# A change to a kernel

A Trainium2 kernel in Tile. Each change is traced through the code before it is run; then its result is given, and at the end why.

## The inputs

From the reference program:

~~~python
D_MODEL = 1024
BATCH = 1
SEQ = 512
DEPTH = 1
CHUNK = 64
N_MEM = 256
EPS = 1e-6
ROPE_THETA = 10000.0
NEG = -1e30
A_HEADS = 4
A_DK = 64
A_DV = 2 * A_DK
A_QK_W = A_HEADS * 2 * A_DK
A_WIDTH = A_HEADS * A_DV
Q_BLOCK = 128
B_HEADS = 8
B_DH = 64
B_WIDTH = B_HEADS * B_DH
B_LEFT_CHUNKS = 8
B_MAX_REL = 256
X_HEADS = 4
X_DH = D_MODEL // X_HEADS
D_FF = -(-(8 * D_MODEL) // (3 * 256)) * 256
OFF_QA = 0
OFF_KA = OFF_QA + A_QK_W
OFF_VA = OFF_KA + A_QK_W
OFF_QB = OFF_VA + A_WIDTH
OFF_KB = OFF_QB + B_WIDTH
OFF_VB = OFF_KB + B_WIDTH
OFF_GA = OFF_VB + B_WIDTH
OFF_GB = OFF_GA + D_MODEL
IN_COLS = OFF_GB + D_MODEL
DEPTH_2 = 2
QBLOCK = 64
N_EVEN = (DEPTH_2 + 1) // 2
N_ODD = DEPTH_2 // 2
A_HEADS_2 = 8
A_HEAD_DIM = 64
A_WIDTH_2 = A_HEADS_2 * A_HEAD_DIM
IDX_HEADS = 16
IDX_DIM = 64
TOPK_MAX = 256
REL_BUCKETS = 32
REL_MAX_DIST = 128
B_GROUPS = 8
B_GROUP_DIM = 64
B_WIDTH_2 = B_GROUPS * B_GROUP_DIM
B_CHUNK = 128
C_HEADS = 8
C_KEY_DIM = 128
C_VAL_DIM = 128
D_FF_2 = 2816
def setup_inputs(seed=0):
    out = dict(first_inputs(seed))
    for name, value in second_inputs(seed + 1).items():
        if name != "x":
            out[name + "_2"] = value
    return out
def setup_inputs(seed=0):
    import zlib
    import numpy as np
    out = dict(_drawn_inputs(seed))
    spreads = {}
    factors = {'rel_bias': 5.01,
     'norm_cross_g': 4.871,
     'norm_mem_g': 3.845,
     'ab_idx_k_norm_2': 196.992,
     'ab_b_s_2': 57.557,
     'ffn_conv_b_2': 21.002,
     'norm_ffn_g': 4.368,
     'rel_bias_2': 11.158,
     'hgrn_lb_2': 6.696,
     'ab_gmlp_norm_2': 24.859,
     'c_out_norm_2': 17.11,
     'ffn_norm_2': 8.0}
    for name, (base, spread) in spreads.items():
        noise = np.random.default_rng([zlib.crc32(name.encode()), seed]).standard_normal(out[name].shape)
        drawn = base * np.exp(spread * noise) if base else spread * noise
        out[name] = __import__('jax').numpy.asarray(drawn.astype(out[name].dtype))
    for name, factor in factors.items():
        out[name] = (out[name] * factor).astype(out[name].dtype)
    return out
~~~

## The kernel

This version passes the check below. Parts that the changes do not touch are left out, as marked.

~~~python
import math
from contextlib import ExitStack, contextmanager
import numpy as np
import concourse.bass as bass
import concourse.tile as tile
from concourse import mybir
F32 = mybir.dt.float32
F32R = mybir.dt.float32r
BF = mybir.dt.bfloat16
U8 = mybir.dt.uint8
AF = mybir.ActivationFunctionType
ALU = mybir.AluOpType
AX = mybir.AxisListType
P = 128
T = 512
D = 1024
KT = 8
NM = 256
FF = 2816
FT = 22
EPS = 1e-6
NEG = -1e30
CUT = 64
UNITS = {"x": 9, "o": 16, "c": 5, "t": 4, "g": 21, "h": 8, "a": 9, "y": 10}
WBUFS = 2
ZBUFS = 3
RBUFS = 3
RATE = {"a": 7, "b": 5, "x": 3.5, "i": 1, "s": 1.6, "d": 2, "h": 4.5}
HEAD_EVERY = 5
LEAD0 = 16, 8
LEAD = 6, 10
WARM = 11
MTAG = ["g"] * 18 + ["y"] * 10 + ["h"] * 8 + ["a"] * 8
GB = "hhhhgggg"
QK_B = (1, 0), (0, 0), (1, 1), (1, 2), (0, 1), (0, 2), (1, 3), (0, 3)
UPTO = 99
DUMPS = {}
VEC_COLS = {}
def vec_layout():
    cols, at = {}, 0
    for name, n in (
        ("norm_mix_g", 8), ("norm_cross_g", 8), ("norm_mem_g", 8), ("norm_ffn_g", 8),
        ("norm_final_g", 8), ("mix0", 8), ("mix1", 8), ("ffn0", 8), ("ffn1", 8),
        ("final2", 8), ("lb0", 8), ("lb1", 8), ("subln", 1), ("c_out", 1), ("ikn", 1), ("gmlp", 4),
        ("cw00", 44), ("cw01", 44), ("cw02", 44), ("cb0", 44),
        ("cw10", 44), ("cw11", 44), ("cw12", 44), ("cb1", 44),
    ):
        cols[name] = at
        at += n
    return cols, at
VC, NV = vec_layout()
def groups(n, head):
    return [(0, head)] + [(a, 1) for a in range(head, n)]
class Kern:
    def __init__(self, tc, ctx, d):
        self.tc, self.nc, self.d = tc, tc.nc, d
        self.ahead, self.slow = [], True
        self.line, self.owed = [], 0
        ctxp = lambda **k: ctx.enter_context(tc.tile_pool(**k))
        self.cp = ctxp(name="const", bufs=1)
        self.wp = ctxp(name="wts", bufs=2)
        self.up = ctxp(name="unit", bufs=1)
        self.sp = ctxp(name="small", bufs=16)
        self.bp = ctxp(name="bias", bufs=4)
        self.pg = ctxp(name="pg", bufs=4, space=bass.MemoryType.PSUM)
        self.ps = ctxp(name="ps", bufs=2, space=bass.MemoryType.PSUM)
        self.pt = ctxp(name="pt", bufs=1, space=bass.MemoryType.PSUM)
        self.po = ctxp(name="po", bufs=1, space=bass.MemoryType.PSUM)
        self.dp = ctxp(name="scratch", bufs=1, space=bass.MemoryType.DRAM)
    def u(self, name, tag, dt=F32):
        return self.up.tile([P, T], dt, name=name, tag="u" + tag, bufs=UNITS[tag])
    def small(self, name, n=4, parts=P):
        return self.sp.tile([parts, n], F32, name=name, tag=f"s{n}")
    def col(self, name, k=0):
        c = VC[name] + k
        return self.vecs[:, c:c + 1]
    def load(self, src):
        raw = self.wp.tile([P, 1024], F32, name="wraw", tag="wraw", bufs=RBUFS)
        w = src.shape[1]
        self.wdma = self.nc.sync.dma_start(raw[:, :w], src).ins
        return raw
    def stream(self, src, eng=None):
        nc = self.nc
        eng = eng or nc.vector
        w = src.shape[2]
        for c in range(src.shape[0]):
            raw = self.ahead.pop(0) if self.ahead else self.load(src[c])
            hi = self.wp.tile([P, 1024], F32R, name="whi", tag="whi", bufs=WBUFS)
            lo = self.wp.tile([P, 1024], F32R, name="wlo", tag="wlo", bufs=WBUFS)
            with self.tc.high_priority():
                step = w // 2 if self.slow else w
                for a in range(0, w, step):
                    p = slice(a, a + step)
                    nc.scalar.copy(hi[:, p], raw[:, p])
                    eng.tensor_tensor(lo[:, p], raw[:, p], hi[:, p], op=ALU.subtract)
                self.slow = False
            yield hi, lo
    def blocks(self, src, eng):
        for hi, lo in self.stream(src, eng):
            for b in range(0, 1024, P):
                yield hi[:, b:b + P], lo[:, b:b + P]
    def mm3(self, out, w, x, start, stop):
        mm = self.nc.tensor.matmul
        mm(out, w[0], x[0], start=start, stop=False)
        mm(out, w[0], x[1], start=False, stop=False)
        return mm(out, w[1], x[0], start=False, stop=stop).ins
    def fm(self, src, xs, evac, first=0, head=1, eng=None):
        kt = len(xs)
        blk = self.blocks(src, eng)
        for n0, g in groups(src.shape[0] * 8 // kt, head):
            pss = []
            for k in range(kt):
                for n in range(g):
                    while xs[k] is None:
                        yield False
                    w = xs[k][0].shape[1]
                    if k == 0:
                        pss.append(self.pg.tile([P, T], F32, name="pg", tag="pg"))
                    self.mm = self.mm3(pss[n][:, :w], next(blk), xs[k], k == 0, k == kt - 1)
                    if k == kt - 1:
                        evac(first + n0 + n, pss[n])
                    yield True
    def tm512(self, src, xs, evac, eng=None):
        nt = xs[0][0].shape[1] // P
        pss = [None] * nt
        for c, (hi, lo) in enumerate(self.stream(src, eng)):
            for j in range(nt):
                if c == 0:
                    pss[j] = self.pg.tile([P, T], F32, name="pg", tag="pg")
                ts = slice(j * P, j * P + P)
                for k in range(2):
                    xh, xl = xs[2 * c + k]
                    s = slice(k * 512, k * 512 + 512)
                    self.mm = self.mm3(pss[j], (xh[:, ts], xl[:, ts]), (hi[:, s], lo[:, s]),
                                       c == 0 and k == 0, c == 3 and k == 1)
                    if c == 3 and k == 1:
                        evac(j, pss[j])
                    yield True
    def run(self, *gens):
        for g in gens:
            for ok in g:
                assert ok
    def lead(self, gen, n):
        for _ in range(n):
            assert next(gen)
        return self.tc.issue_after(self.mm)
    def fill(self, n):
        self.owed = min(self.owed + n, 40)
        while self.owed >= 1 and self.line:
            ok = next(self.line[0], None)
            if ok is None:
                self.line.pop(0)
            elif ok:
                self.owed -= 1
            else:
                return
        if not self.line:
            self.owed = 0
    def finish(self, gen=None):
        while self.line and (gen is None or gen in self.line):
            g = self.line.pop(0)
            self.run(g)
            if g is gen:
                return
    def split(self, src, name, scale=None, n=T, tag="o", tag2=None):
        nc = self.nc
        h = self.u(name + "h", tag, F32R)
        l = self.u(name + "l", tag2 or tag, F32R)
        if scale is None:
            nc.scalar.copy(h[:, :n], src)
            nc.vector.tensor_tensor(l[:, :n], src, h[:, :n], op=ALU.subtract)
        else:
            nc.scalar.activation(h[:, :n], src, AF.Copy if isinstance(scale, float) else AF.Identity, scale=scale)
            nc.vector.scalar_tensor_tensor(l[:, :n], src, scale, h[:, :n].bitcast(F32),
                                           op0=ALU.mult, op1=ALU.subtract)
        return h[:, :n], l[:, :n]
# ... lines 177 to 190 left out
    def token_mean(self, acc, n=T, div=D, parts=P, eps=EPS):
        nc = self.nc
        nt = n // P
        ps = self.pt.tile([P, T], F32, name="pst", tag="pt")
        for j in range(nt):
            nc.tensor.matmul(ps[:, j:j + 1], acc[:parts, j * P:j * P + P], self.ones[:parts, 0:1],
                             start=True, stop=True)
        ms = self.small("ms")
        nc.vector.tensor_scalar(ms[:, :nt], ps[:, :nt], 1.0 / div, eps, op0=ALU.mult, op1=ALU.add)
        return ms
    def norm(self, gen, acc):
        with self.lead(gen, LEAD[0]):
            rs = self.rsqrt(self.token_mean(acc))
        dg = self.diag(rs)
        with self.lead(gen, LEAD[1]):
            return rs, self.bcast(rs, dg=dg)
    def rsqrt(self, ms, n=4):
        rs = self.small("rs", ms.shape[1])
        self.rs = self.nc.gpsimd.tensor_tensor(rs[:, :n], ms[:, :n], self.mhalf[:, :n], op=ALU.pow).ins
        return rs
    def diag(self, rs, n=T):
        nc, nt = self.nc, n // P
        out, rest = [], rs
        with self.tc.high_priority():
            for i in range(2):
                r = self.sp.tile([P, 4], F32R, name="rsr", tag="r4")
# ... lines 217 to 226 left out
    def bcast(self, rs, n=T, dg=None):
        nc = self.nc
        ps = self.pt.tile([P, T], F32, name="psb", tag="pt")
        for i, t in enumerate(dg or self.diag(rs, n)):
            nc.tensor.matmul(ps[:, :n], self.onesr, t[:, :n], start=i == 0, stop=i == 1)
        out = self.u("rsb", "c")
        nc.scalar.copy(out[:, :n], ps[:, :n])
        return out
    def along(self, rs, n):
        ps = self.pt.tile([P, T], F32, name="psb", tag="pt")
        for j in range(n // P):
            self.nc.tensor.matmul(ps[:, j * P:j * P + P], rs[:, j:j + 1].to_broadcast([P, P]), self.ident,
                                  start=True, stop=True)
        return ps
    def consts(self):
        nc, d = self.nc, self.d
        self.vecs = self.cp.tile([P, NV + 1], F32, name="vecs")
        self.ident = self.cp.tile([P, P], F32, name="ident")
        self.identb = self.cp.tile([P, P], BF, name="identb")
        self.ones = self.cp.tile([P, P], F32, name="ones")
        self.onesr = self.cp.tile([P, P], F32R, name="onesr")
        self.mhalf = self.cp.tile([P, 32], F32, name="mhalf")
        self.corner = self.cp.tile([P, CUT], BF, name="corner")
        self.zq, self.zn = [[self.cp.tile([P, P], F32R, name=f"zq{a}{n}") for n in range(ZBUFS)] for a in range(2)], 0
# ... lines 251 to 254 left out
        ps = self.ps.tile([P, T], F32, name="warm", tag="ps")
        for _ in range(WARM):
# ... lines 257 to 262 left out
    def more_consts(self):
        nc, d = self.nc, self.d
        nc.sync.dma_start(self.ident, d["ident"])
        nc.sync.dma_start(self.vecs[:, 8:NV], d["vecs"][:, 8:])
        nc.vector.tensor_copy(self.identb, self.ident)
    def toeplitz(self, ext):
        dr = self.dp.tile([8, 32, 768], F32, name="ext_dram")
        for c, e in enumerate(ext):
            self.nc.gpsimd.dma_start(dr[:, :, c * 384:c * 384 + 384], e[:, None, :].to_broadcast([8, 32, 384]))
        def load(h, mask):
            bt = self.bp.tile([P, 512], F32, name="bt", tag="bt")
            for a in range(4):
                src = bass.AP(tensor=dr.tensor, offset=dr.offset + h * 32 * 768 + 255 - 32 * a,
                              ap=[[767, 32], [1, 512]])
                with self.tc.issue_after(self.rs):
                    self.nc.gpsimd.dma_start(bt[32 * a:32 * a + 32], src)
            if mask:
                self.nc.gpsimd.memset(bt[:CUT, 512 - CUT:], NEG)
            return bt
        return load
    def bias_attention(self, qT, kT, v, load, masks, out, rate, packed=False):
        nc = self.nc
        st = {}
        def step(p, i):
            W = P * (i + 1)
# ... lines 288 to 292 left out
            for a in range(2):
                h, r = 2 * p + a, slice(64 * a, 64 * a + 64)
                ps = self.ps.tile([P, T], F32, name="psc", tag="ps")
# ... lines 296 to 314 left out
            for a in range(2):
                pt = self.pt.tile([P, T], F32, name="ptr", tag="pt")
# ... lines 317 to 323 left out
            if i == 0:
                st[p, "po"] = self.po.tile([P, T], F32, name="po", tag="po")
# ... lines 326 to 333 left out
        self.pipeline([step(p, i) for p in range(4) for i in range(4)], rate, 2)
    def pipeline(self, steps, rate, every=1):
        live, steps, r = [], list(steps), 0
        while live or steps:
            with self.tc.issue_after(self.mm), self.tc.high_priority():
                live = [g for g in live if next(g, self) is not self]
                if steps and r % every == 0:
                    s = steps.pop(0)
                    if next(s, self) is not self:
                        live.append(s)
            r += 1
            self.fill(rate)
# ... lines 346 to 358 left out
    def pack_k(self, z, tag):
        lo, out = self.u("kl", tag, F32R), []
        for a in (0, 64):
            t = self.u("khh", tag, F32R)
            for b in (0, 64):
                self.nc.scalar.copy(t[b:b + 64], z[a:a + 64])
            self.nc.vector.tensor_tensor(lo[a:a + 64], z[a:a + 64], t[a:a + 64], op=ALU.subtract)
            out.append((t, lo))
        return out
    def pad_q(self, q, a, i):
        z = self.zq[a // 64][self.zn % (2 * ZBUFS) // 2]
        self.zn += 1
        self.nc.gpsimd.tensor_copy(z[a:a + 64], q[a:a + 64, i * P:i * P + P])
        return z
    def score(self, ps, q, k, w, i, W, last=True):
        q = q[:, i * P:i * P + P]
        self.nc.tensor.matmul(ps[:, :W], q, k[0][:, :W], start=True, stop=False)
        self.nc.tensor.matmul(ps[:, :W], q if w is None else w, k[1][:, :W], start=False, stop=last)
    def to_feature(self, o, name, scale=None, tag="y"):
        nc = self.nc
        pt = self.pt.tile([P, T], F32, name="ptf", tag="pt")
        for f in range(4):
            nc.tensor.transpose(pt[:, f * P:f * P + P], o[:, f * P:f * P + P], self.ident)
        return self.split(pt, name, scale, tag=tag)
    def gelu2(self, u, t):
        nc = self.nc
        nc.scalar.activation(t, u, AF.Square, scale=math.sqrt(0.044715))
        nc.vector.scalar_tensor_tensor(t, t, 1.0, u, op0=ALU.add, op1=ALU.mult)
        nc.scalar.activation(t, t, AF.Tanh, scale=math.sqrt(2.0 / math.pi))
        nc.vector.scalar_tensor_tensor(t, t, 1.0, u, op0=ALU.add, op1=ALU.mult)
    def dump(self, name, tiles):
        if name in DUMPS:
            for k, t in enumerate(tiles):
                self.nc.sync.dma_start(self.d["dump_" + name][k], t)
    def mix(self):
# ... lines 394 to 397 left out
        raw = self.wp.tile([P, 1024], F32, name="wraw", tag="wraw", bufs=RBUFS)
# ... lines 399 to 413 left out
        def rope(dst, pack):
            def evac(n, ps):
                r, sw = self.u("rope", "y"), self.u("sw", "t")
                with self.tc.high_priority():
                    for b in range(0, P, 32):
                        nc.scalar.copy(sw[b:b + 32], ps[b ^ 32:(b ^ 32) + 32])
                    nc.vector.tensor_tensor(r, ps, cos, op=ALU.mult)
                    nc.vector.tensor_tensor(sw, sw, sin, op=ALU.mult)
                    nc.vector.tensor_tensor(r, r, sw, op=ALU.add)
                    dst[2 * n:2 * n + 2] = pack(r)
            return evac
        def tok(dst, nm):
            def evac(j, ps):
                t = self.u(nm, "g")
                nc.scalar.activation(t, ps, AF.Identity, scale=rst[:, j:j + 1])
                dst[j] = t
            return evac
        va = [None] * 4
        first = self.tm512(w[8:12], op, tok(va, "va"))
# ... lines 433 to 443 left out
        lv = self.u("lv", "a")[:, :256]
        nc.sync.dma_start(lv, bass.AP(tensor=d["lam"].tensor, offset=d["lam"].offset, ap=[[0, P], [1, 256]]))
        lp = self.u("lp", "a")
        ls = self.cp.tile([P, 4], F32, name="ls")
# ... lines 448 to 456 left out
        g8 = self.cp.tile([P, 1], F32, name="g8")
# ... lines 458 to 468 left out
        def step(h, i):
            W = P * (i + 1)
# ... lines 471 to 478 left out
            for c in range(2):
                ps = self.ps.tile([P, T], F32, name="psa", tag="ps")
# ... lines 481 to 494 left out
            pt = self.pt.tile([P, T], F32, name="pta", tag="pt")
# ... lines 496 to 500 left out
            if i == 0:
                st[h, "po"] = self.po.tile([P, T], F32, name="poa", tag="po")
# ... lines 503 to 514 left out
        qb, kb, vb = [None] * 8, [None] * 8, [None] * 4
        def heads(n, ps):
            key, p = QK_B[n]
            z = self.u("zb", "t")
            nc.vector.tensor_tensor(z, ps, rsb if key else rs8, op=ALU.mult)
            if key:
                kb[2 * p:2 * p + 2] = self.pack_k(z, "g")
            else:
                qb[2 * p:2 * p + 2] = self.pack_q(z, "yy" if p == 0 else "hh")
        tg = {}
        def gate(which, tag):
            def evac(n, ps):
                z = self.u("zg", tag[n])
                nc.vector.tensor_tensor(z, ps, rsb, op=ALU.mult)
                nc.scalar.activation(z, z, AF.Tanh, scale=0.5)
                tg[which, n] = z
            return evac
        mo = [None] * KT
        def merge(which):
            def evac(n, ps):
                m = tg[which, n]
                nc.vector.scalar_tensor_tensor(m, m, 1.0, ps, op0=ALU.add, op1=ALU.mult)
                if which == "b":
                    (nc.vector if n > 2 else nc.gpsimd).tensor_tensor(m, m, tg["a", n], op=ALU.add)
                    mo[n] = self.split(m, "mo", 0.5)
            return evac
        ybh = [None] * 4
        qk = self.fm(w[16:24], op, heads)
        self.line = pairs[3:6] + [self.tm512(w[12:16], op, tok(vb, "vb"))] + pairs[6:] + [
            qk, self.fm(w[24:32], op, gate("a", "g" * 8))]
        self.pipeline([step(h, i) for h in range(4) for i in range(4)], RATE["a"])
# ... lines 546 to 551 left out
    def head_norm(self, o, nh):
        nc = self.nc
        r3 = lambda a: a.rearrange("p (h e) -> p h e", h=nh)
        sq = self.u("hsq", "a")
        ss = self.small("hss", 4)
        nc.scalar.activation(sq, o, AF.Square)
        nc.vector.tensor_reduce(ss[:, :nh], r3(sq), axis=AX.X, op=ALU.add)
        nc.vector.tensor_scalar(ss[:, :nh], ss[:, :nh], 1.0 / P, EPS, op0=ALU.mult, op1=ALU.add)
        rs = self.rsqrt(ss, nh)
        nc.vector.tensor_tensor(r3(o), r3(o), rs[:, :nh, None].to_broadcast([P, nh, P]), op=ALU.mult)
    def residual_steps(self, w, op, xs, head=4):
        out = [None] * KT
        def evac(n, ps):
            t = self.u("x", "x")
            self.nc.vector.tensor_tensor(t, ps, xs[n], op=ALU.add)
            out[n] = t
        return out, self.fm(w, op, evac, 0, head)
    def residual(self, w, op, xs, name, head=1):
        out, steps = self.residual_steps(w, op, xs, head)
        self.run(steps)
        self.dump(name, out)
        return out
    def cross(self, xs):
# ... lines 575 to 580 left out
        mm = [me[k // 2][:, (k % 2) * NM:(k % 2) * NM + NM] for k in range(KT)]
# ... lines 582 to 593 left out
        def evk(n, ps):
            if n % 2 == 0:
                kt[n // 2] = self.u("kmem", "t")
            c = slice((n % 2) * NM, (n % 2) * NM + NM)
            nc.vector.tensor_tensor(kt[n // 2][:, c], ps[:, :NM], msb[:, :NM], op=ALU.mult)
            if n % 2:
                kt[n // 2] = self.split(kt[n // 2], "kmem", tag="g")
        def evv(half):
            def evac(j, ps):
                vt[j, half] = self.split(ps, "vmem", mst[:, j:j + 1], tag="g")
            return evac
# ... lines 605 to 620 left out
        qs = {}
        def evq(n, ps):
            t = self.u("qx", "t")
            nc.vector.tensor_tensor(t, ps, rsb, op=ALU.mult)
            qs[n] = self.split(t, "qx", tag="g")
# ... lines 626 to 629 left out
        self.line = prod + [com]
        def step(h, i):
            if i == 0:
                self.finish(prod[h])
            ps = self.ps.tile([P, T], F32, name="psx", tag="ps")
# ... lines 635 to 649 left out
            pt = self.pt.tile([P, T], F32, name="ptx", tag="pt")
# ... lines 651 to 659 left out
            for f in range(2):
                po = self.po.tile([P, T], F32, name="pox", tag="po")
# ... lines 662 to 666 left out
        self.pipeline([step(h, i) for h in range(4) for i in range(4)], RATE["x"])
# ... lines 668 to 670 left out
    def relative(self):
        nc, d = self.nc, self.d
        rb2 = self.cp.tile([32, 8], F32, name="rb2")
        nc.sync.dma_start(rb2, d["rb2"])
        ext = []
        for c in range(2):
# ... lines 677 to 679 left out
            ps = self.pt.tile([P, T], F32, name="pse", tag="pt")
# ... lines 681 to 692 left out
        def evac(n, ps):
            if n % 2 == 0:
                z = self.u("zf", "t")
                nc.vector.tensor_tensor(z, ps, rsb, op=ALU.mult)
                nc.scalar.activation(z, z, AF.Silu)
                nc.gpsimd.tensor_tensor(z, z, rsb, op=ALU.mult)
                hold[n // 2] = z
            else:
                z = hold.pop(n // 2)
                nc.vector.tensor_tensor(z, ps, z, op=ALU.mult)
                m.append(self.split(z, "m", tag=MTAG[2 * len(m)], tag2=MTAG[2 * len(m) + 1]))
# ... lines 704 to 709 left out
    def gather(self, xs):
        nc, d = self.nc, self.d
        gg = self.cp.tile([P, 8], F32, name="gg")
# ... lines 713 to 718 left out
        iw = self.cp.tile([P, 64], F32, name="iw")
        def evi(n, ps):
            if n:
                iq.extend(self.pack_q(ps, "hy"))
                return
            raw = self.u("ikraw", "a")
            nc.vector.tensor_tensor(raw[:80], ps[:80], rsb[:80], op=ALU.mult)
            sq = self.u("iksq", "t")
            nc.scalar.activation(sq[:64], raw[:64], AF.Square)
            ikb = self.bcast(self.rsqrt(self.token_mean(sq, T, 64, 64)))
            ik = self.u("ik", "t")
            nc.vector.scalar_tensor_tensor(ik[:64], raw[:64], self.col("ikn")[:64], ikb[:64],
                                           op0=ALU.mult, op1=ALU.mult)
            kh, kl = self.u("ikh", "a", F32R), self.u("ikl", "a", F32R)
            for a in (0, 64):
                nc.scalar.copy(kh[a:a + 64], ik[:64])
                nc.vector.tensor_tensor(kl[a:a + 64], ik[:64], kh[:64], op=ALU.subtract)
            pw = self.pt.tile([P, T], F32, name="psw", tag="pt")
            for j in range(4):
                nc.tensor.transpose(pw[:, j * 16:j * 16 + 16], raw[64:80, j * P:j * P + P], self.ident[64:80, 64:80])
            for j in range(4):
                nc.vector.tensor_scalar(iw[:, j * 16:j * 16 + 16], pw[:, j * 16:j * 16 + 16], rst[:, j:j + 1],
                                        1.0 / 32.0, op0=ALU.mult, op1=ALU.mult)
            idx["k"] = kh, kl
        q, k, v = [None] * 8, [None] * 8, [None] * 4
        def evq(n, ps):
            z = self.u("zq", "t")
            with self.tc.high_priority():
                nc.vector.tensor_tensor(z, ps, rs8, op=ALU.mult)
                q[2 * n:2 * n + 2] = self.pack_q(z, "yy")
        def evk(n, ps):
            z = self.u("zk", "t")
            with self.tc.high_priority():
                nc.vector.tensor_tensor(z, ps, rsb, op=ALU.mult)
                k[2 * n:2 * n + 2] = self.pack_k(z, "g")
        def evv(j, ps):
            t = self.u("v2", "g")
            nc.scalar.activation(t, ps, AF.Identity, scale=rst[:, j:j + 1])
            v[j] = t
# ... lines 758 to 769 left out
        self.line = [gen, self.fm(w[9:13], op, evq, eng=nc.gpsimd),
                     self.fm(w[13:17], op, evk, eng=nc.gpsimd),
                     self.tm512(w[17:21], op, evv, nc.gpsimd)]
        masks = [(self.corner, CUT)] + [None] * 3
        acc = {}
        def score(i, h):
            W = P * (i + 1)
            ps = self.ps.tile([P, T], F32, name="psi", tag="ps")
# ... lines 778 to 789 left out
        def select(i, r):
            W = P * (i + 1)
            a = acc[i][:, :W]
            m8 = self.small("m8", 8)
            nc.vector.max(m8, a)
            nc.vector.match_replace(a, m8, a, -3e38)
            if r == 15:
                mk = self.u("mk", "c", BF)
                nc.vector.tensor_scalar(mk[:, :W], a, -2e38, NEG, op0=ALU.is_gt, op1=ALU.mult)
                masks[i] = (mk[:, :W], 0)
# ... lines 800 to 831 left out
        def evg(j, ps):
            u, t = self.u("vu", "t"), self.u("vg", "g")
            nc.scalar.activation(u, ps, AF.Identity, scale=rst[:, j:j + 1])
            self.gelu2(u, t)
            nc.scalar.activation(u, t, AF.Square, scale=0.5, accum_out=vss[:, j:j + 1])
            vg[j] = t
        yb = [None] * 4
        def evu(n, ps):
            if n == 0:
                nc.vector.tensor_scalar(vss, vss, 1.0 / 512.0, EPS, op0=ALU.mult, op1=ALU.add)
                vrs = self.rsqrt(vss)
                for j in range(4):
# ... lines 844 to 847 left out
            pv = self.ps.tile([P, T], F32, name="pvg", tag="ps")
            for b in range(4):
                for half in range(2):
                    g = 2 * n + half
                    nc.tensor.matmul(pv[64 * half:64 * half + 64, b * P:b * P + P],
                                     vg[b][:, g * 64:g * 64 + 64], wst[g], start=True, stop=True)
            y = self.u("yg", "t")
            r3 = lambda t: t.rearrange("p (b i) -> p b i", b=4)
            nc.vector.scalar_tensor_tensor(r3(y), r3(pv), self.col("gmlp", n),
                                           bs[:, n:n + 1, :].to_broadcast([P, 4, P]), op0=ALU.mult, op1=ALU.add)
            nc.gpsimd.tensor_tensor(y, y, u, op=ALU.mult)
            yb[n] = self.split(y, "yb2", 0.5, tag="h")
        ya = [None] * 4
        part, first = self.residual_steps(d["ab_out"][:4], yb, xs)
        out, second = self.residual_steps(d["ab_out"][4:], ya, part)
        self.line = [self.tm512(w[21:25], op, evg, nc.gpsimd), self.fm(w[25:29], op, evu), first, second]
        self.bias_attention(q, k, v, self.load_rel, masks, ya, RATE["d"], True)
        self.finish()
        self.dump("x2_mix0", out)
        return out
    def conv_ffn(self, xs, l):
# ... lines 869 to 872 left out
        def evac(n, ps):
# ... lines 874 to 878 left out
            for sh, j in ((2, 0), (1, 1)):
                nc.vector.scalar_tensor_tensor(y[:, sh:], z[:, :T - sh], self.col(f"cw{l}{j}", f), y[:, sh:],
                                               op0=ALU.mult, op1=ALU.add)
            if n % 2 == 0:
                nc.scalar.activation(y, y, AF.Silu)
                hold[n // 2] = y
            else:
                nc.vector.tensor_tensor(y, y, hold.pop(n // 2), op=ALU.mult)
                m.append(self.split(y, "m2", tag=MTAG[2 * len(m)], tag2=MTAG[2 * len(m) + 1]))
        gen = self.fm(d[f"ffn_up{l}"], op, evac, 0, 4)
        rsb = self.norm(gen, acc)[1]
        self.run(gen)
        return m
    def recur(self, xs):
# ... lines 893 to 896 left out
        lbs = self.cp.tile([P, 48], F32, name="lbs")
        l0, l1 = (self.vecs[:, VC[n]:VC[n] + 8] for n in ("lb0", "lb1"))
        part = lambda a: lbs[:, 8 * a:8 * a + 8]
        tt = nc.vector.tensor_tensor
        tt(part(0), l0, l1, op=ALU.max)
        tt(part(1), l0, part(0), op=ALU.subtract)
        tt(part(2), l1, part(0), op=ALU.subtract)
        nc.scalar.activation(lbs[:, 8:24], lbs[:, 8:24], AF.Exp)
        tt(part(3), part(1), part(2), op=ALU.add)
        nc.vector.reciprocal(part(3), part(3))
        tt(part(1), part(1), part(3), op=ALU.mult)
        tt(part(2), part(2), part(3), op=ALU.mult)
        tt(part(4), part(1), part(2), op=ALU.add)
        tt(part(4), part(4), part(1), op=ALU.subtract)
        nc.vector.tensor_scalar(part(5), part(4), -1.0, 1.0, op0=ALU.mult, op1=ALU.add)
        lm = self.cp.tile([P, 256], U8, name="lm")
        st = self.u("lvst", "a")[:, :256]
        with self.tc.issue_after(self.wdma):
            nc.sync.dma_start(st, d["levels"])
        nc.vector.tensor_copy(lm, st)
        levels = self.cp.tile([P, 6, 4, 32], U8, name="levels")
        nc.vector.tensor_copy(levels, lm[:, 64:].rearrange("p (l t) -> p l t", l=6)[:, :, None].to_broadcast([P, 6, 4, 32]))
        abuf = self.u("abuf", "c")
        with self.tc.issue_after(self.rs):
            nc.gpsimd.memset(abuf, 0.0)
            ab = [self.cp.tile([P, 4, P], F32, name=f"ab{n}") for n in range(2)]
            for t in ab:
                nc.gpsimd.memset(t[64:, :, :64], 0.0)
        it = {}
        on = [None] * 8
        def evi(half):
            def evac(j, ps):
                t = self.u("itok", "g")
                nc.scalar.activation(t, ps, AF.Identity, scale=rst[:, j:j + 1])
                it[half, j] = t
            return evac
        zs = {}
        def evfq(n, ps):
            z = self.u("zfq", "g")
            nc.vector.tensor_tensor(z, ps, rsb, op=ALU.mult)
            zs[n] = z
        def grow(ks, qs, dec, m):
            v4 = lambda t: t.rearrange("p (n a m) -> p n a m", a=2, m=m)
            d2 = dec.rearrange("p (n a) -> p n a", a=2)
            w = [P, T // (2 * m), m]
            nc.vector.tensor_tensor(v4(ks)[:, :, 0], v4(ks)[:, :, 0], d2[:, :, 1:2].to_broadcast(w), op=ALU.mult)
            nc.vector.tensor_tensor(v4(qs)[:, :, 1], v4(qs)[:, :, 1], d2[:, :, 0:1].to_broadcast(w), op=ALU.mult)
        def head(h):
            hc = slice((h % 4) * P, (h % 4) * P + P)
            itok = [it[h // 4, j][:, hc] for j in range(4)]
            zf, zq = zs[2 * h], zs[2 * h + 1]
            nc.scalar.activation(zf, zf, AF.Sigmoid)
            sq = self.u("sgq", "h")
            nc.scalar.activation(sq, zq, AF.Sigmoid)
            q = zq
            nc.gpsimd.tensor_tensor(q, q, sq, op=ALU.mult)
            g = zf
            nc.vector.tensor_scalar(g, g, part(5)[:, h:h + 1], part(4)[:, h:h + 1], op0=ALU.mult, op1=ALU.add)
            ks = self.u("ks", "h")
            nc.vector.tensor_scalar(ks, g, -1.0, 1.0, op0=ALU.mult, op1=ALU.add)
            qs = self.u("qs", "h")
            nc.vector.tensor_tensor(qs, q, g, op=ALU.mult)
            dt = self.u("dt", "a")
            dec, at, w = [g], 0, T
            while w > 4:
                w //= 2
                pair = dec[-1].rearrange("p (n a) -> p n a", a=2)
                dec.append(dt[:, at:at + w])
                nc.gpsimd.tensor_tensor(dec[-1], pair[:, :, 0], pair[:, :, 1], op=ALU.mult)
                at += w
            yield
            A = abuf[:, (h % 2) * 256:(h % 2) * 256 + 256]
            for lv in range(7):
                if lv > 1:
                    grow(ks, qs, dec[lv - 2], 1 << (lv - 2))
                m = 1 << max(lv - 1, 0)
                second = lambda t: t.rearrange("p (n a m) -> p n a m", a=2, m=m)[:, :, 1]
                n = 32 if lv else 64
                ps = self.ps.tile([P, T], F32, name="pl", tag="ps")
                for c in range(8):
                    r, s = (c % 2) * 64, slice(c * 64, c * 64 + 64)
                    nc.tensor.matmul(ps[r:r + 64, (c // 2) * n:(c // 2) * n + n], ks[:, s],
                                     second(qs[:, s]) if lv else q[:, s], start=True, stop=True)
                if lv:
                    yield
                    v3 = lambda t: t.rearrange("p (n m) -> p n m", m=m)
                    nc.vector.copy_predicated(second(A), v3(levels[:, lv - 1].rearrange("p j t -> p (j t)")),
                                              v3(ps[:, :4 * n]))
                else:
                    r3 = lambda t: t.rearrange("p (j t) -> p j t", j=4)
                    nc.vector.copy_predicated(r3(A), lm[:, None, :64].to_broadcast([P, 4, 64]), r3(ps[:, :4 * n]))
            grow(ks, qs, dec[5], 32)
            ps = self.ps.tile([P, T], F32, name="pl", tag="ps")
            for j in range(4):
                nc.tensor.matmul(ps[:64, j * 64:j * 64 + 64], ks[:, j * P:j * P + 64], qs[:, j * P + 64:j * P + P],
                                 start=True, stop=True)
            yield
            AB = ab[h % 2]
            r3 = lambda t: t.rearrange("p (j t) -> p j t", j=4)
            nc.scalar.copy(AB[:64, :, 64:], r3(ps[:64, :256]))
            nc.scalar.copy(AB[:64, :, :64], r3(A[:64]))
            nc.scalar.copy(AB[64:, :, 64:], r3(A[64:]))
            grow(ks, qs, dec[6], 64)
            yield
            pt = self.pt.tile([P, T], F32, name="ptk", tag="pt")
            for j in range(3):
                nc.tensor.transpose(pt[:, j * P:j * P + P], ks[:, j * P:j * P + P], self.ident)
            kst = self.u("kst", "a")
            nc.scalar.copy(kst[:, :384], pt[:, :384])
            S = self.u("S", "a")
            sl = lambda j: S[:, j * P - P:j * P]
            yield
            pu = self.ps.tile([P, T], F32, name="pu", tag="ps")
            for j in range(3):
                s = slice(j * P, j * P + P)
                nc.tensor.matmul(pu[:, s], kst[:, s], itok[j], start=True, stop=True)
            nc.vector.tensor_copy(sl(1), pu[:, :P])
            for j in (1, 2):
                nc.vector.scalar_tensor_tensor(sl(j + 1), sl(j), dec[7][:, j:j + 1], pu[:, j * P:j * P + P],
                                               op0=ALU.mult, op1=ALU.add)
            yield
            po = self.po.tile([P, T], F32, name="poh", tag="po")
            for j in range(4):
                s = slice(j * P, j * P + P)
                nc.tensor.matmul(po[:, s], AB[:, j], itok[j], start=True, stop=j == 0)
                if j:
                    nc.tensor.matmul(po[:, s], qs[:, s], sl(j), start=False, stop=True)
            o = self.u("ho", "y")
            nc.scalar.copy(o, po)
            self.head_norm(o, 4)
            yield
            on[h] = o
        fq = [self.fm(w[8 + 2 * h:10 + 2 * h], op, evfq, 2 * h) for h in range(8)]
        ti = [self.tm512(w[4 * half:4 * half + 4], op, evi(half)) for half in range(2)]
        y = [None] * 8
        sg = [None] * 8
        def evg(h, ps):
            z = sg[h] = self.u("zg2", "g")
            nc.vector.tensor_tensor(z, ps, rsb, op=ALU.mult)
            sg2 = self.u("sg2", "a")
            nc.scalar.activation(sg2, z, AF.Sigmoid)
            nc.gpsimd.tensor_tensor(z, z, sg2, op=ALU.mult)
            out_head(h)
        def out_head(h):
            z = sg[h]
            if z is None or on[h] is None:
                return
            pt = self.pt.tile([P, T], F32, name="pto", tag="pt")
            for j in range(4):
                nc.tensor.transpose(pt[:, j * P:j * P + P], on[h][:, j * P:j * P + P], self.ident)
            nc.vector.scalar_tensor_tensor(z, pt, self.col("c_out"), z, op0=ALU.mult, op1=ALU.mult)
            y[h] = self.split(z, "yh", tag="g", tag2="h")
        out, steps = self.residual_steps(d["c_out"], y, xs)
        rst, rsb = self.norm(ti[0], acc)
        self.run(ti[0])
        self.line = fq[:4] + [ti[1]] + fq[4:] + [self.fm(w[24:32], op, evg), steps]
        def heads(h):
            self.finish(ti[h // 4])
            self.finish(fq[h])
            yield from head(h)
            out_head(h)
        self.pipeline([heads(h) for h in range(8)], RATE["h"], HEAD_EVERY)
        self.finish()
        self.dump("x2_mix1", out)
        return out
    def last(self, w, m, xs, out):
        nc = self.nc
        xg, acc = [], []
        def gained(x, n, tag):
            t = self.u("xfin", tag)[:, :x.shape[1]]
            nc.scalar.activation(t, x, AF.Identity, scale=self.col("final2", n))
            return t
        def evac(n, ps):
            t = self.u("x", "x")
            nc.vector.tensor_tensor(t, ps, xs[n], op=ALU.add)
            sq = self.u("sq", "t")
            nc.scalar.activation(sq, t, AF.Square)
            if acc:
                nc.vector.tensor_tensor(acc[0], acc[0], sq, op=ALU.add)
            else:
                acc.append(sq)
            xg.append(gained(t, n, "o"))
        self.run(self.fm(w[:-3], m, evac))
        H = T // 2
        for half in range(2):
            c = slice(half * H, half * H + H)
            def evac_last(_, ps):
                n = KT - 1
                t, sq = self.u("x7", "c")[:, :H], self.u("sq7", "c")[:, :H]
                nc.vector.tensor_tensor(t, ps[:, :H], xs[n][:, c], op=ALU.add)
                nc.scalar.activation(sq, t, AF.Square)
                pt = self.pt.tile([P, T], F32, name="pst", tag="pt")
                for j in range(2):
                    for a, stop in ((acc[0][:, c], False), (sq, True)):
                        nc.tensor.matmul(pt[:, j:j + 1], a[:, j * P:j * P + P], self.ones[:, 0:1],
                                         start=not stop, stop=stop)
                ms = self.small("ms")
                nc.vector.tensor_scalar(ms[:, :2], pt[:, :2], 1.0 / D, EPS, op0=ALU.mult, op1=ALU.add)
                xl = gained(t, n, "c")
                ps = self.along(self.rsqrt(ms, 2), H)
                rsb = self.u("rsb", "c")
                nc.scalar.copy(rsb[:, :H], ps[:, :H])
                for k in range(KT):
                    o = self.u("fin", "g")[:, :H]
                    eng, r = (nc.gpsimd, rsb) if k in (2, 5) else (nc.vector, ps)
                    eng.tensor_tensor(o, xg[k][:, c] if k < n else xl, r[:, :H], op=ALU.mult)
                    (nc.scalar if k % 2 else nc.sync).dma_start(out[k][:, c], o)
            self.run(self.fm(w[-3:], [(h[:, c], l[:, c]) for h, l in m], evac_last))
def body(tc, d, out):
    with ExitStack() as ctx:
        K = Kern(tc, ctx, d)
# ... lines 1108 to 1119 left out
        if UPTO >= 7:
            m = K.conv_ffn(xs, 1)
            K.last(d["ffn_down1"], m, xs, out)
        else:
            for k in range(KT):
                K.nc.sync.dma_start(out[k], xs[k])
def fm(w, head=1):
    k, n = w.shape
    w = w.reshape(k // P, P, n // P, P)
    w = np.concatenate([w[:, :, a:a + g].transpose(0, 2, 1, 3).reshape(-1, P, P) for a, g in groups(n // P, head)])
    w = np.concatenate([w, np.zeros((-len(w) % 8, P, P), w.dtype)])
    return w.reshape(-1, 8, P, P).transpose(0, 2, 1, 3).reshape(-1, P, 1024)
def tm(w):
    k, n = w.shape
    return w.reshape(k // 256, 2, P, n // 512, 512).transpose(3, 0, 2, 1, 4).reshape(-1, P, 1024)
def pair(a, b):
    k, n = a.shape
    return np.stack([a.reshape(k, n // P, P), b.reshape(k, n // P, P)], 2).reshape(k, 2 * n)
def prep(x, mem, norm_mix_g, w_in, lam_q1, lam_k1, lam_q2, lam_k2, subln_g, rel_bias, w_up_a, w_up_b,
# ... lines 1139 to 1142 left out
    f = np.float32
    c = lambda v: np.ascontiguousarray(v.reshape(-1, P).T)
    a = {}
    a["xT"] = x[0].T.reshape(KT, P, T)
# ... lines 1147 to 1199 left out
    lv = [(s // (2 * m) == t[:, :32] // m) & (s // m % 2 == 0) for m in (1, 2, 4, 8, 16, 32)]
# ... lines 1201 to 1207 left out
def kernel(**inputs):
# ... lines 1209 to 1213 left out
    for name, a in arrays.items():
        d[name] = nc.dram_tensor("in_" + name, a.shape, mybir.dt.from_np(a.dtype), kind="ExternalInput").ap()
    for name, shape in DUMPS.items():
        d["dump_" + name] = nc.dram_tensor("dump_" + name, shape, F32, kind="ExternalOutput").ap()
    out = nc.dram_tensor("out_d", (KT, P, T), F32, kind="ExternalOutput").ap()
# ... lines 1219 to 1223 left out
~~~

## The check

Each version is built for the chip and then run in the instruction-level simulator with its race detector on. The run must end, and the outputs must be finite and agree with the reference within bounds. A version can fail by a data race, a semaphore race, a deadlock, NaN or inf, wrong values, a read of memory that it has not written, or a refusal by the build. The simulator fills memory that was never written with NaN and refuses most reads of bytes that still belong to an earlier tile. Tile gives a tile its slot at its first write; tiles of one tag take their slots in the order in which the code first writes them, while other ready work may be reordered; a deadlock over slots is found when the kernel is built.

## Change 1, to the kernel above

~~~diff
--- before.py
+++ after.py
@@ -25,8 +25,8 @@
 WBUFS = 2
 ZBUFS = 3
 RBUFS = 3
-RATE = {"a": 7, "b": 5, "x": 3.5, "i": 1, "s": 1.6, "d": 2, "h": 4.5}
-HEAD_EVERY = 5
+RATE = {"a": 7, "b": 5, "x": 3.5, "i": 1, "s": 1.6, "d": 2, "h": 6.5}
+PAIR_EVERY = 8
 LEAD0 = 16, 8
 LEAD = 6, 10
 WARM = 11
@@ -914,8 +914,8 @@
         with self.tc.issue_after(self.wdma):
             nc.sync.dma_start(st, d["levels"])
         nc.vector.tensor_copy(lm, st)
-        levels = self.cp.tile([P, 6, 4, 32], U8, name="levels")
-        nc.vector.tensor_copy(levels, lm[:, 64:].rearrange("p (l t) -> p l t", l=6)[:, :, None].to_broadcast([P, 6, 4, 32]))
+        levels = self.cp.tile([P, 6, 8, 32], U8, name="levels")
+        nc.vector.tensor_copy(levels, lm[:, 64:].rearrange("p (l t) -> p l t", l=6)[:, :, None].to_broadcast([P, 6, 8, 32]))
         abuf = self.u("abuf", "c")
         with self.tc.issue_after(self.rs):
             nc.gpsimd.memset(abuf, 0.0)
@@ -932,72 +932,105 @@
             return evac
         zs = {}
         def evfq(n, ps):
-            z = self.u("zfq", "g")
+            z = zs[n] = self.u("zfq", "g")
+            h = n // 2
             nc.vector.tensor_tensor(z, ps, rsb, op=ALU.mult)
-            zs[n] = z
+            if n % 2:
+                sq = self.u("sgq", "a")
+                nc.scalar.activation(sq, z, AF.Sigmoid)
+                nc.gpsimd.tensor_tensor(z, z, sq, op=ALU.mult)
+            else:
+                nc.scalar.activation(z, z, AF.Sigmoid)
+                nc.vector.tensor_scalar(z, z, part(5)[:, h:h + 1], part(4)[:, h:h + 1], op0=ALU.mult, op1=ALU.add)
         def grow(ks, qs, dec, m):
             v4 = lambda t: t.rearrange("p (n a m) -> p n a m", a=2, m=m)
             d2 = dec.rearrange("p (n a) -> p n a", a=2)
             w = [P, T // (2 * m), m]
             nc.vector.tensor_tensor(v4(ks)[:, :, 0], v4(ks)[:, :, 0], d2[:, :, 1:2].to_broadcast(w), op=ALU.mult)
             nc.vector.tensor_tensor(v4(qs)[:, :, 1], v4(qs)[:, :, 1], d2[:, :, 0:1].to_broadcast(w), op=ALU.mult)
-        def head(h):
+        def pair(h):
+            ks, qs, dec = [], [], []
+            for a in range(2):
+                g, q = zs[2 * (h + a)], zs[2 * (h + a) + 1]
+                ks.append(self.u("ks", "h"))
+                nc.vector.tensor_scalar(ks[a], g, -1.0, 1.0, op0=ALU.mult, op1=ALU.add)
+                qs.append(self.u("qs", "h"))
+                nc.vector.tensor_tensor(qs[a], q, g, op=ALU.mult)
+                dt = self.u("dt", "t")
+                dec.append([g])
+                at, w = 0, T
+                while w > 4:
+                    w //= 2
+                    two = dec[a][-1].rearrange("p (n a) -> p n a", a=2)
+                    dec[a].append(dt[:, at:at + w])
+                    nc.gpsimd.tensor_tensor(dec[a][-1], two[:, :, 0], two[:, :, 1], op=ALU.mult)
+                    at += w
+            yield
+            qf = [zs[2 * (h + a) + 1] for a in range(2)]
+            def second(t, m):
+                return t.rearrange("p (n a m) -> p n a m", a=2, m=m)[:, :, 1]
+            def scores(lv, behind=None):
+                m = 1 << max(lv - 1, 0)
+                n = 32 if lv else 64
+                ps = self.ps.tile([P, T], F32, name="pl", tag="ps")
+                for a in (1, 0):
+                    with self.tc.issue_after(behind or self.mm):
+                        for c in range(8):
+                            r, s, at = (c % 2) * 64, slice(c * 64, c * 64 + 64), (4 * a + c // 2) * n
+                            behind_next = nc.tensor.matmul(
+                                ps[r:r + 64, at:at + n], ks[a][:, s],
+                                second(qs[a][:, s], m) if lv else qf[a][:, s], start=True, stop=True).ins
+                    behind = behind_next
+                return ps, behind
+            def keep(lv, ps):
+                v3 = lambda t: t.rearrange("p (n m) -> p n m", m=m)
+                m = 1 << max(lv - 1, 0)
+                if lv:
+                    nc.vector.copy_predicated(second(abuf, m), v3(levels[:, lv - 1].rearrange("p j t -> p (j t)")),
+                                              v3(ps[:, :256]))
+                else:
+                    r3 = lambda t: t.rearrange("p (j t) -> p j t", j=8)
+                    nc.vector.copy_predicated(r3(abuf), lm[:, None, :64].to_broadcast([P, 8, 64]), r3(ps))
+            ps, behind = scores(1)
+            keep(0, scores(0, behind)[0])
+            yield
+            for lv in range(2, 7):
+                keep(lv - 1, ps)
+                for a in range(2):
+                    grow(ks[a], qs[a], dec[a][lv - 2], 1 << (lv - 2))
+                ps, _ = scores(lv)
+                yield
+            keep(6, ps)
+            ps, behind = self.ps.tile([P, T], F32, name="pl", tag="ps"), self.mm
+            for a in range(2):
+                grow(ks[a], qs[a], dec[a][5], 32)
+            for a in (1, 0):
+                with self.tc.issue_after(behind):
+                    for j in range(4):
+                        behind_next = nc.tensor.matmul(
+                            ps[:64, a * 256 + j * 64:a * 256 + j * 64 + 64], ks[a][:, j * P:j * P + 64],
+                            qs[a][:, j * P + 64:j * P + P], start=True, stop=True).ins
+                behind = behind_next
+            yield
+            r3 = lambda t: t.rearrange("p (j t) -> p j t", j=4)
+            for a in range(2):
+                c = slice(a * 256, a * 256 + 256)
+                nc.scalar.copy(ab[a][:64, :, 64:], r3(ps[:64, c]))
+                nc.scalar.copy(ab[a][:64, :, :64], r3(abuf[:64, c]))
+                nc.scalar.copy(ab[a][64:, :, 64:], r3(abuf[64:, c]))
+                grow(ks[a], qs[a], dec[a][6], 64)
+            yield
+            first, other = [tail(h + a, ks[a], qs[a], dec[a], ab[a]) for a in range(2)]
+            next(first)
+            yield
+            for _ in range(3):
+                next(first, None)
+                next(other)
+                yield
+            next(other, None)
+        def tail(h, ks, qs, dec, AB):
             hc = slice((h % 4) * P, (h % 4) * P + P)
             itok = [it[h // 4, j][:, hc] for j in range(4)]
-            zf, zq = zs[2 * h], zs[2 * h + 1]
-            nc.scalar.activation(zf, zf, AF.Sigmoid)
-            sq = self.u("sgq", "h")
-            nc.scalar.activation(sq, zq, AF.Sigmoid)
-            q = zq
-            nc.gpsimd.tensor_tensor(q, q, sq, op=ALU.mult)
-            g = zf
-            nc.vector.tensor_scalar(g, g, part(5)[:, h:h + 1], part(4)[:, h:h + 1], op0=ALU.mult, op1=ALU.add)
-            ks = self.u("ks", "h")
-            nc.vector.tensor_scalar(ks, g, -1.0, 1.0, op0=ALU.mult, op1=ALU.add)
-            qs = self.u("qs", "h")
-            nc.vector.tensor_tensor(qs, q, g, op=ALU.mult)
-            dt = self.u("dt", "a")
-            dec, at, w = [g], 0, T
-            while w > 4:
-                w //= 2
-                pair = dec[-1].rearrange("p (n a) -> p n a", a=2)
-                dec.append(dt[:, at:at + w])
-                nc.gpsimd.tensor_tensor(dec[-1], pair[:, :, 0], pair[:, :, 1], op=ALU.mult)
-                at += w
-            yield
-            A = abuf[:, (h % 2) * 256:(h % 2) * 256 + 256]
-            for lv in range(7):
-                if lv > 1:
-                    grow(ks, qs, dec[lv - 2], 1 << (lv - 2))
-                m = 1 << max(lv - 1, 0)
-                second = lambda t: t.rearrange("p (n a m) -> p n a m", a=2, m=m)[:, :, 1]
-                n = 32 if lv else 64
-                ps = self.ps.tile([P, T], F32, name="pl", tag="ps")
-                for c in range(8):
-                    r, s = (c % 2) * 64, slice(c * 64, c * 64 + 64)
-                    nc.tensor.matmul(ps[r:r + 64, (c // 2) * n:(c // 2) * n + n], ks[:, s],
-                                     second(qs[:, s]) if lv else q[:, s], start=True, stop=True)
-                if lv:
-                    yield
-                    v3 = lambda t: t.rearrange("p (n m) -> p n m", m=m)
-                    nc.vector.copy_predicated(second(A), v3(levels[:, lv - 1].rearrange("p j t -> p (j t)")),
-                                              v3(ps[:, :4 * n]))
-                else:
-                    r3 = lambda t: t.rearrange("p (j t) -> p j t", j=4)
-                    nc.vector.copy_predicated(r3(A), lm[:, None, :64].to_broadcast([P, 4, 64]), r3(ps[:, :4 * n]))
-            grow(ks, qs, dec[5], 32)
-            ps = self.ps.tile([P, T], F32, name="pl", tag="ps")
-            for j in range(4):
-                nc.tensor.matmul(ps[:64, j * 64:j * 64 + 64], ks[:, j * P:j * P + 64], qs[:, j * P + 64:j * P + P],
-                                 start=True, stop=True)
-            yield
-            AB = ab[h % 2]
-            r3 = lambda t: t.rearrange("p (j t) -> p j t", j=4)
-            nc.scalar.copy(AB[:64, :, 64:], r3(ps[:64, :256]))
-            nc.scalar.copy(AB[:64, :, :64], r3(A[:64]))
-            nc.scalar.copy(AB[64:, :, 64:], r3(A[64:]))
-            grow(ks, qs, dec[6], 64)
-            yield
             pt = self.pt.tile([P, T], F32, name="ptk", tag="pt")
             for j in range(3):
                 nc.tensor.transpose(pt[:, j * P:j * P + P], ks[:, j * P:j * P + P], self.ident)
@@ -1026,6 +1059,7 @@
             self.head_norm(o, 4)
             yield
             on[h] = o
+            out_head(h)
         fq = [self.fm(w[8 + 2 * h:10 + 2 * h], op, evfq, 2 * h) for h in range(8)]
         ti = [self.tm512(w[4 * half:4 * half + 4], op, evi(half)) for half in range(2)]
         y = [None] * 8
@@ -1052,10 +1086,9 @@
         self.line = fq[:4] + [ti[1]] + fq[4:] + [self.fm(w[24:32], op, evg), steps]
         def heads(h):
             self.finish(ti[h // 4])
-            self.finish(fq[h])
-            yield from head(h)
-            out_head(h)
-        self.pipeline([heads(h) for h in range(8)], RATE["h"], HEAD_EVERY)
+            self.finish(fq[h + 1])
+            yield from pair(h)
+        self.pipeline([heads(h) for h in range(0, 8, 2)], RATE["h"], PAIR_EVERY)
         self.finish()
         self.dump("x2_mix1", out)
         return out
~~~

### Trace

1. The hunks in order.
   - Constants: `RATE["h"]` becomes 6.5, and `PAIR_EVERY = 8` replaces `HEAD_EVERY = 5`.
   - `levels` doubles to `[P, 6, 8, 32]` U8, from 768 to 1536 bytes per partition.
   - `evfq` now applies the sigmoid and gating itself. Its `sgq` moves from tag `h` to tag `a`.
   - `head(h)` becomes `pair(h)` plus `tail`. `ks`/`qs` (tag `h`, 8 slots) are made for two heads, `dt` moves from `a` to `t` (4 slots), all of `abuf` serves one pair, and the `ps` tag (2 PSUM slots) holds both heads' scores.
   - `tail` ends with `out_head(h)`.
   - `heads` finishes `fq[h + 1]`, and the pipeline gets four pairs, 8 rounds apart.

2. Names and shapes. `second(abuf, m)` covers 256 of 512 columns. It is matched by `levels[:, lv - 1]` (8·32 = 256) and `ps[:, :256]`, where head a fills columns (4a + c//2)·32. Level 0 uses (4a + c//2)·64, up to 512 columns, one 2 KiB bank. GpSimd's new operands (`z`, `sq`, `two`, `dt`) are all SBUF. `tail`, `out_head` and `on` exist before the first generator runs. Growth of `levels` is 768 bytes; the total cannot be formed. Shapes close.

3. Rounds of one pair started at round s:
   - s: `ks`, `qs`, `dt`
   - s+1: `scores(1)`, `scores(0)`, `keep(0)`
   - s+2 to s+6: lv 2 to 6
   - s+7: `keep(6)` and the cross scores
   - s+8: the AB copies
   - s+9: first tail, segment 1 (transposes of `ks`)
   - s+10: first `pu`, other transposes
   - s+11: first `po`, other `pu`
   - s+12: first `on`/`out_head`, other `po`
   - s+13: other `on`/`out_head`

   Starts are s = 0, 8, 16, 24. In each round `live` is stepped before the new pair is popped, and `self.fill(rate)` follows.

4. Is `abuf` overwritten too soon? Pair 0 copies it into `ab` in round 8; pair 2's `keep(0)` writes it in round 9, later in the code, so Tile orders the write after the read. `ab` is rewritten in round 16, after pair 0's last `po` in round 12. `copy_predicated` writes the same positions each time, over the memset zeros. Both hold.

5. Tag `t`: `dt` takes 2 slots per pair, read last through `dec[7]` in the `pu` segments (s+10, s+11). Pairs 0 and 2 hold 4 slots; pair 4 starts in round 16, after pair 0's last read in round 11. That fits.

6. Tag `h`, 8 slots: could it run short? Two overlapping pairs hold 2·4 = 8. The other user is `self.split(z, "yh", tag="g", tag2="h")` in `out_head`, one low tile per head. Those are read by `steps`, whose every output sums over all eight `y`, so none is released before all eight heads are done. The question is how many `y` lows precede pair 6's `ks`/`qs` in round 24.

7. Count the fills. `heads(0)` finishes `fq[0]` and `fq[1]` in round 0. The line then holds `fq2`, `fq3` (2 outputs × 8 k = 16 yields each, 32), `ti[1]` (4 chunks × 4 × 2 = 32), `fq4` to `fq7` (64), the `evg` fm (64), and `steps`. `evg` therefore starts after 128 yields. Each round adds 6.5, and `owed` never nears 40.
   - Before round 8: 52 yields, so `fq3` is already gone.
   - Before round 16: 104, so `ti[1]` and `fq5` are gone.
   - Through round 23: 24 · 6.5 = 156, or 28 yields of `evg`.

   The later `finish` calls therefore pull nothing forward. `evg(0)` needs 136 (round 20, total 136.5), `evg(1)` 144 (round 22, 149.5), `evg(2)` 152 (round 23, 156). `on[0]`, `on[1]`, `on[2]` are set in rounds 12, 13 and 20. So `out_head` writes `y[0]`, `y[1]`, `y[2]` before round 24.

8. Slots of `h` in code order. Pair 0 takes 4, pair 2 takes 4, pair 4 (round 16) reuses pair 0's. Pair 2's are last read in rounds 17 to 20, and `y[0..2]` take three of them. At round 24 pair 4 holds 4 and `y` holds 3, leaving 1 free. Pair 6 asks for 4: `ks6`, `qs6`, `ks7`, `qs7`.

9. Can work later in the code free the other three? `ks6` gets the free slot. Pair 4's `ks4` is released by the transposes of round 25 and `ks5` by those of round 26; these use tag `pt`, needing nothing of pair 6. So `qs6` and `ks7` can get slots. `qs7` needs `qs4` or `qs5`, whose last reader is `nc.tensor.matmul(po[:, s], qs[:, s], sl(j), ...)` in rounds 27 and 28.

10. What does that `po` need? `sl(j)` comes from `pu`, which head 4 allocates from tag `ps` in round 26. In round 25 pair 6 has already written, in code order, `ps, behind = scores(1)` and then `scores(0)`, also tag `ps`. Tiles of a tag are first written in code order, so head 4's `pu` cannot be first written before pair 6's two score tiles. `scores` runs `for a in (1, 0)`, so the first matmul into that tile reads `ks[1]` and `qs[1]`, namely `ks7` and `qs7`.

11. The cycle closes: `qs7` waits for a slot from `qs4` or `qs5`; these wait for `po`; `po` waits for `pu`; `pu` follows pair 6's `scores(1)` in `ps`; `scores(1)` waits for `qs7`. Can a `y` low break it? Their reader `steps` needs `y[4]` to `y[7]`, which lie behind the same `po`. Can the low of `y[3]` help? It is requested in round 24's fill, after pair 6's tiles, and only adds demand.

12. Is the `ps` tag itself enough elsewhere? At round 10, pair 2's `scores(1)` tile is pending and `scores(0)` has been read by `keep(0)`, so `pu` takes that slot. There pair 2's `ks`/`qs` were the 5th to 8th of `h` and available, so the same order is harmless. It turns fatal only in round 24, with three `y` lows resident.

13. Weighing. Arithmetic shapes, `abuf`, `ab`, `t` and `ps` counts close. Tag `h` is one slot short at the last pair, and the tag order of `ps` prevents the release. This follows from fixed code order, so it should hold on every schedule and be met while the kernel is built, ahead of any value check. The forecast is a deadlock over slots.

Verdict before the run: it deadlocks (chance of passing: 4 in 100).

### Result

The version deadlocked.

~~~text
DeadlockException: Deadlock detected!
Tile qs_14611 (needed by I-14612, InstTensorTensor from kernel.py::958) is waiting for a slot of tag 'uh' of pool 'unit' (bufs=8); all of that tag's slots are held by ks_14597, ks_14609, qs_14078, qs_14090, qs_14599, yhl_14415, yhl_14505, yhl_14565.
Tile poh_14880 (needed by I-14881, InstMatmult from kernel.py::1054) is waiting for a slot of tag 'po' of pool 'po' (bufs=1); all of that tag's slots are held by poh_14798.
Tile whi_15111 (needed by I-15113, InstTensorCopy from kernel.py::94) is waiting for a slot of tag 'whi' (without tag= or offset=, a tile's tag is its name) of pool 'wts' (bufs=2); all of that tag's slots are held by whi_15002, whi_15057.
Tile pg_15013 (needed by I-15014, InstMatmult from kernel.py::104) is waiting for a slot of tag 'pg' (without tag= or offset=, a tile's tag is its name) of pool 'pg' (bufs=4); all of that tag's slots are held by pg_14845, pg_14931, pg_14999, pg_15009.
Tile wraw_15295 (needed by I-15296, InstDMACopy from kernel.py::80) is waiting for a slot of tag 'wraw' (without tag= or offset=, a tile's tag is its name) of pool 'wts' (bufs=3); all of that tag's slots are held by wraw_15109, wraw_15213, wraw_15262.
If the tiles on a line above must be live at the same time, raise bufs= for their tag or give some of them another tag.
  line 1252, in kernel: with tile.TileContext(nc) as tc:
~~~

## Trying a fix

Steps 9 to 11 found this: qs_14611 is qs7, qs_14078 and qs_14090 are pair 4's, ks_14597, qs_14599 and ks_14609 pair 6's; the yhl tiles are three y lows. Both pairs need all eight uh slots, so y lows must leave; tag y has ten slots and eight ho.

~~~diff
--- before.py
+++ after.py
@@ -1080,5 +1080,5 @@
                 nc.tensor.transpose(pt[:, j * P:j * P + P], on[h][:, j * P:j * P + P], self.ident)
             nc.vector.scalar_tensor_tensor(z, pt, self.col("c_out"), z, op0=ALU.mult, op1=ALU.mult)
-            y[h] = self.split(z, "yh", tag="g", tag2="h")
+            y[h] = self.split(z, "yh", tag="g", tag2="y")
         out, steps = self.residual_steps(d["c_out"], y, xs)
         rst, rsb = self.norm(ti[0], acc)
~~~

Tag h then serves only ks and qs, four per pair, and pair 2's four are free by round 20. In tag y each head keeps ho or its low, with one extra during the handover: at most nine of ten. Tag g peaks near 17 of 21. No slot is added. The left-out lines, the 768 bytes of levels and a later race or value fault remain the risks, so a pass is likely but not certain. Chance of passing: 82 in 100.

The patched version passed the check.

The pass confirms that tag `y` can hold `ho` and the lows; it does not measure the forecast's peaks, and the patched version was not run on a chip. "Both pairs need all eight uh slots" is too strong: once the transposes free `ks4` and `ks5`, six are needed, so two lows would fit and not every low "must leave". The patch cures the fault, adds no slot and gives up no part of the change.

## Why change 1 failed

The stated rule decides: tiles of one tag are first written in code order, so a slot never comes free when its release needs a tile that stands, in its own tag's order, behind a tile whose first write needs that slot. Here head 4's `pu` stands in `ps` behind pair 6's score tiles, whose first write reads `qs7`. `ps` is absent from the message; that link is read from the code. Before the change a head started every five rounds, and head 5's `pu`, in round 35, stood ahead of head 7's tiles, so its `qs` could be released.

On a chip. The build stops while the instructions are being ordered, so no program exists and nothing reaches a chip.

The trace in hindsight. The forecast was right, by the same cause. Steps 7 to 11 decided it, and they hold: the yield count to three resident lows, the slot count in `h`, and the order in `ps` that closes the loop. Step 6 took it that the left-out lines keep nothing in tag `h` at that point; the holders listed in the message bear that out. The result settles that no later work frees the slot that the last `qs` needs. The patched version keeps the rate, the pairing and the order in `ps`, and takes the lows out of `h`.

To carry over. When a change to a pipelined kernel alters a fill rate or pairs two heads, count per round how many long-lived outputs already sit in each tag when the last group asks for its slots. Then check that every slot it still needs can be freed without a tile that stands, in any tag's write order, behind a tile whose first write itself waits for that slot.
